# A change to a kernel

A Trainium2 kernel in Tile for eight cores. Each change is traced through the code before it is run; then its result is given, and at the end why.

## The inputs

From the reference program:

~~~python
D_MODEL = 1024
BATCH = 1
SEQ = 256
DEPTH = 2
HEAD_DIM = 64
ROT_DIM = HEAD_DIM // 4
ROPE_THETA = 500000.0
QBLOCK = 128
EPS = 1e-6
MLA_HEADS = 8
MLA_Q_RANK = 256
MLA_KV_RANK = 128
MLA_NOPE = 64
MLA_ROPE = 32
MLA_V = 64
DIL_GROUPS = ((128, 1), (512, 4), (2048, 16))
DIL_HEADS = 4
DSA_HEADS = 8
IDX_HEADS = 8
IDX_DIM = 64
TOPK_MAX = 256
IN_SIZES = (MLA_Q_RANK, MLA_KV_RANK, MLA_ROPE,
            3 * DIL_HEADS * HEAD_DIM, 3 * DIL_HEADS * HEAD_DIM, 3 * DIL_HEADS * HEAD_DIM,
            DSA_HEADS * HEAD_DIM, HEAD_DIM, HEAD_DIM, IDX_HEADS * IDX_DIM, IDX_DIM, IDX_HEADS)
C_IN = sum(IN_SIZES)
N_BRANCH = 3
N_GROUPS = 4
EXPERTS_PER_GROUP = 8
N_EXPERTS = N_GROUPS * EXPERTS_PER_GROUP
TOP_K_SUB = 2
D_EXPERT = 256
kernel_name = "hybrid_mla_dilated_dsa_hmoe_deepnorm"
F32 = jnp.float32
_drawn_inputs = setup_float32
def setup_float32(seed: int = 0) -> dict:
    key = jax.random.key(0)
    ks = jax.random.split(key, 24)
    L, D = DEPTH, D_MODEL
    beta = (8 * DEPTH) ** -0.25
    def nrm(k, shape, scale):
        return jax.random.normal(k, shape, F32) * scale
    return {
        "x": nrm(ks[0], (BATCH, SEQ, D), 1.0),
        "w_in": nrm(ks[1], (L, D, C_IN), D ** -0.5),
        "q_norm_g": 1.0 + nrm(ks[2], (L, MLA_Q_RANK), 0.01),
        "w_uq": nrm(ks[3], (L, MLA_Q_RANK, MLA_HEADS * (MLA_NOPE + MLA_ROPE)), MLA_Q_RANK ** -0.5),
        "kv_norm_g": 1.0 + nrm(ks[4], (L, MLA_KV_RANK), 0.01),
        "w_ukv": nrm(ks[5], (L, MLA_KV_RANK, MLA_HEADS * (MLA_NOPE + MLA_V)), MLA_KV_RANK ** -0.5),
        "w_gate": nrm(ks[6], (L, D, N_BRANCH * D), D ** -0.5),
        "b_gate": nrm(ks[7], (L, N_BRANCH * D), 0.01),
        "w_a": nrm(ks[8], (L, MLA_HEADS * MLA_V, D), beta * (MLA_HEADS * MLA_V) ** -0.5),
        "w_b": nrm(ks[9], (L, DIL_HEADS * HEAD_DIM, D), beta * (DIL_HEADS * HEAD_DIM) ** -0.5),
        "w_c": nrm(ks[10], (L, DSA_HEADS * HEAD_DIM, D), beta * (DSA_HEADS * HEAD_DIM) ** -0.5),
        "w_o": nrm(ks[11], (L, D, D), beta * D ** -0.5),
        "ln1_g": 1.0 + nrm(ks[12], (L, D), 0.01),
        "ln1_b": nrm(ks[13], (L, D), 0.01),
        "w_group": nrm(ks[14], (L, D, N_GROUPS), D ** -0.5),
        "b_group": nrm(ks[15], (L, N_GROUPS), 0.01),
        "w_sub": nrm(ks[16], (L, D, N_EXPERTS), D ** -0.5),
        "b_sub": nrm(ks[17], (L, N_EXPERTS), 0.01),
        "w1": nrm(ks[18], (L, N_EXPERTS, D, D_EXPERT), D ** -0.5),
        "w3": nrm(ks[19], (L, N_EXPERTS, D, D_EXPERT), D ** -0.5),
        "w2": nrm(ks[20], (L, N_EXPERTS, D_EXPERT, D), beta * D_EXPERT ** -0.5),
        "ln2_g": 1.0 + nrm(ks[21], (L, D), 0.01),
        "ln2_b": nrm(ks[22], (L, D), 0.01),
    }
def setup_float32(seed=0):
    import zlib
    import numpy as np
    out = dict(_drawn_inputs(seed))
    spreads = {}
    factors = {'q_norm_g': 8.0,
     'kv_norm_g': 8.0,
     'b_gate': 8.0,
     'ln1_g': 3.029,
     'ln1_b': 2.994,
     'b_group': 7.02,
     'b_sub': 8.0,
     'ln2_g': 3.394,
     'ln2_b': 3.534}
    for name, (base, spread) in spreads.items():
        noise = np.random.default_rng([zlib.crc32(name.encode()), seed]).standard_normal(out[name].shape)
        drawn = base * np.exp(spread * noise) if base else spread * noise
        out[name] = jnp.asarray(drawn.astype(out[name].dtype))
    for name, factor in factors.items():
        out[name] = (out[name] * factor).astype(out[name].dtype)
    return out
def setup_inputs():
    return {k: jnp.asarray(v).astype(jnp.bfloat16) for k, v in setup_float32(0).items()}
~~~

## The kernel

This version passes the check below. Parts that the changes do not touch are left out, as marked.

~~~python
import numpy as np
import ml_dtypes
from concourse import mybir
import concourse.bass as bass
from concourse.expressions import smin, smax
G = [list(range(8))]
AF = mybir.ActivationFunctionType
OP = mybir.AluOpType
AX = mybir.AxisListType
BF = mybir.dt.bfloat16
F16 = mybir.dt.float16
F32 = mybir.dt.float32
ALPHA = 4.0 ** 0.25
NEG = -1.0e30
SENT = -3.0e38
EPS = 1e-6
K = 1024
ORDER = """
J M J P M J P P J M C C G M M G X M G M M D S M L k2 M D M S D M S k1 B B B
"""
DEEP = 1
NEWTON = 0
CORES = ("core_a", "core_b", "hbm")
def input_shard_spec():
    return {
        "w_gate": (None, None, CORES),
        "b_gate": (None, CORES),
        "w1": (None, CORES, None, None),
        "w3": (None, CORES, None, None),
        "w2": (None, CORES, None, None),
    }
def rope_tables():
    t = np.arange(256, dtype=np.float64)
    inv_p = 500000.0 ** (-np.arange(0, 16, 2, dtype=np.float64) / 16)
    inv_m = 500000.0 ** (-np.arange(0, 32, 2, dtype=np.float64) / 32)
    ap = t[:, None] * inv_p[None]
    am = t[:, None] * inv_m[None]
    return np.cos(ap), np.sin(ap), np.cos(am), np.sin(am)
def build_tables():
    cp, sp, cm, sm = rope_tables()
    itab = np.zeros((128, 2, 256))
    for p in range(128):
        d = p % 64
        f = d % 8
        itab[p, 0] = cp[:, f] if d < 16 else 1.0
        if d < 16:
            itab[p, 1] = -sp[:, f] if d < 8 else sp[:, f]
    kk = np.arange(256)
    masks = np.zeros((8, 128, 4, 256), np.float32)
    for c in range(8):
        q = 32 * c + np.arange(128) % 32
        d = q[:, None] - kk[None]
        masks[c, :, 0] = np.where(d >= 0, 0, NEG)
        masks[c, :, 1] = np.where((d >= 0) & (d <= 128), 0, NEG)
# ... lines 55 to 74 left out
    for pp in range(128):
        dd = pp % 32
        f = dd % 16
        ctab[pp, 0] = cm[:, f]
        ctab[pp, 1] = -sm[:, f] if dd < 16 else sm[:, f]
    cols["ktab"] = ctab.reshape(128, 512)
    cols["krt"] = np.concatenate([ctab[0:32, 0], ctab[0:32, 1], np.zeros((64, 256))])
# ... lines 82 to 88 left out
def kernel(tc, ins, outs):
# ... lines 90 to 103 left out
    with es:
        cst = es.enter_context(tc.sbuf_pool(name="cst", bufs=1))
        wp2 = es.enter_context(tc.sbuf_pool(name="wp2", bufs=1))
        wp1 = es.enter_context(tc.sbuf_pool(name="wp1", bufs=1))
        act = es.enter_context(tc.sbuf_pool(name="act", bufs=1))
        reg = es.enter_context(tc.sbuf_pool(name="reg", bufs=1))
        tmp = es.enter_context(tc.sbuf_pool(name="tmp", bufs=1))
# ... lines 111 to 113 left out
        def ps(name, dt=F32, n=512):
            return psp.tile([128, n], dt, name=name, tag="mm")
        def ps2(name):
            return psa.tile([128, 1024], F32, name=name, tag="acc")
        xn = reg.tile([128, 2, 1024], BF, name="xn", offset=0)
        nc.sync.dma_start(out=xn[:], in_=ins["x"][0].rearrange("(a p) d -> p a d", p=128))
        cc = cst.tile([128, const_np.shape[1]], F16, name="cc")
        nc.sync.dma_start(out=cc[:], in_=d_const[:, :])
        def C(k):
            o, n = off[k]
            return cc[:, o:o + n]
        W = [dict(), dict()]
        chain = []
        touched = {}
        def bulk(o, i):
            d = nc.sync.dma_start(out=o, in_=i)
            if len(chain) > DEEP:
                tc.add_manual_dep(d.ins, chain[-1 - DEEP].ins.name, mybir.DependencyInfo(mybir.DependencyClass.Sync, mybir.DependencyReason.DATA), reason="pacing")
            chain.append(d)
        def touch(dst, src):
            if src is not None and touched.get(id(src), 0) <= DEEP:
                touched[id(src)] = touched.get(id(src), 0) + 1
                nc.gpsimd.tensor_copy(dst, src)
        def load_proj(l, gate=None):
            win = wp2.tile([128, 8, 384], BF, name="win")
            touch(win[0:1, 0, 0:1], gate)
            src = ins["w_in"][l].rearrange("(k p) c -> p k c", p=128)
            bulk(win[:, :, 0:256], src[:, :, bass.ds(qstart, 256)])
            bulk(win[:, :, 256:384], src[:, :, bass.ds(vstart, 128)])
            W[l]["win"] = win
        def load_idx(l, gate=None):
            wx = wp2.tile([128, 8, 712], BF, name="wx")
            touch(wx[0:1, 0, 0:1], gate)
            bulk(wx[:], ins["w_in"][l].rearrange("(k p) c -> p k c", p=128)[:, :, 3232:3944])
            W[l].update(wx=wx)
        def prep_idx(l):
            wx = W[l]["wx"]
            wik = wp2.tile([128, 8, 2, 2, 64], BF, name="wik")
            for i, c in ((1, 640), (0, 0)):
                for j in range(2):
                    nc.gpsimd.tensor_copy(wik[:, :, i, j, :], wx[:, :, c:c + 64])
            W[l].update(wik=wik)
            wl = W[l]["wl"]
            nc.gpsimd.tensor_copy(wl[:, :, 416:432], wl[:, :, 400:416])
            nc.gpsimd.tensor_copy(wl[:, :, 432:448], wl[:, :, 384:400])
        def load_gate(l, gate=None):
            wg = wp2.tile([128, 8, 384], BF, name="wg")
            touch(wg[0:1, 0, 0:1], gate)
            bulk(wg[:], ins["w_gate"][l].rearrange("(k p) c -> p k c", p=128))
            W[l].update(wg=wg)
        def load_mla(l, gate=None):
            wl = wp2.tile([128, 8, 448], BF, name="wl")
            touch(wl[0:1, 0, 0:1], gate)
            bulk(wl[:, :, 0:416], ins["w_in"][l].rearrange("(k p) c -> p k c", p=128)[:, :, 0:416])
            wuq = wp1.tile([128, 2, 768], BF, name="wuq")
            touch(wuq[0:1, 0, 0:1], gate)
            bulk(wuq[:], ins["w_uq"][l].rearrange("(k p) c -> p k c", p=128))
            wukv = wp1.tile([128, 1024], BF, name="wukv")
            touch(wukv[0:1, 0:1], gate)
            bulk(wukv[:], ins["w_ukv"][l])
            W[l].update(wl=wl, wuq=wuq, wukv=wukv)
        def prep_mla(l):
            wl, wuq, wukv = (W[l][n_] for n_ in ("wl", "wuq", "wukv"))
            wkv = wp2.tile([128, 2, 8, 64], BF, name="wkv")
            wk = wukv[:].rearrange("p (h s d) -> p h s d", h=8, s=2)
            for j in range(2):
                nc.gpsimd.tensor_copy(wkv[:, j], wk[:, :, j, :])
            psX = ps("psX", BF, 1024)
            for m in range(4):
                nc.tensor.transpose(psX[:, m * 128:(m + 1) * 128], wkv[:, 0, 2 * m:2 * m + 2].rearrange("p h d -> p (h d)"), identb[:])
            wkT = wp2.tile([128, 4, 128], BF, name="wkT")
            nc.any.tensor_copy(wkT[:].rearrange("p m d -> p (m d)"), psX[:, 0:512])
            wqn = wp2.tile([128, 2, 8, 64], BF, name="wqn")
            wqr = wp2.tile([128, 2, 2, 8, 32], BF, name="wqr")
            wq = wuq[:].rearrange("p k (h d) -> p k h d", h=8)
            nc.gpsimd.tensor_copy(wqn[:], wq[:, :, :, 0:64])
            nc.gpsimd.tensor_copy(wqr[:, 0], wq[:, :, :, 64:96])
            nc.gpsimd.tensor_copy(wqr[:, 1, :, :, 0:16], wq[:, :, :, 80:96])
            nc.gpsimd.tensor_copy(wqr[:, 1, :, :, 16:32], wq[:, :, :, 64:80])
            W[l].update(wkv=wkv, wkT=wkT, wqn=wqn, wqr=wqr)
        def load_router(l, gate=None):
            wr = wp2.tile([128, 8, 36], BF, name="wr")
            br = wp2.tile([32, 36], BF, name="br")
            touch(wr[0:1, 0, 0:1], gate)
            touch(wr[0:1, 0, 4:5], gate)
            touch(br[0:1, 0:1], gate)
            touch(br[0:1, 4:5], gate)
            nc.sync.dma_start(out=wr[:, :, 0:4], in_=ins["w_group"][l].rearrange("(k p) c -> p k c", p=128))
            nc.sync.dma_start(out=wr[:, :, 4:36], in_=ins["w_sub"][l].rearrange("(k p) c -> p k c", p=128))
            nc.sync.dma_start(out=br[:, 0:4], in_=ins["b_group"][l:l + 1].to_broadcast([32, 4]))
            nc.sync.dma_start(out=br[:, 4:36], in_=ins["b_sub"][l:l + 1].to_broadcast([32, 32]))
            W[l].update(wr=wr, br=br)
        def load_out(l, gate=None):
            wabc = wp1.tile([128, 10, 1024], BF, name="wabc")
            wo = wp1.tile([128, 8, 1024], BF, name="wo")
            for k, (a, b) in {"w_a": (0, 4), "w_b": (4, 6), "w_c": (6, 10)}.items():
                touch(wabc[0:1, a, 0:1], gate)
                bulk(wabc[:, a:b], ins[k][l].rearrange("(k p) c -> p k c", p=128))
            for h in range(2):
                touch(wo[0:1, 4 * h, 0:1], gate)
                bulk(wo[:, 4 * h:4 * h + 4], ins["w_o"][l, 512 * h:512 * h + 512].rearrange("(k p) c -> p k c", p=128))
            W[l].update(wabc=wabc, wo=wo)
        def load_moe13(l, gate=None):
            w1 = wp1.tile([128, 4, 8, 256], BF, name="w1")
            w3 = wp1.tile([128, 4, 8, 256], BF, name="w3")
            for e in range(4):
                touch(w1[0:1, e, 0, 0:1], gate)
                touch(w3[0:1, e, 0, 0:1], gate)
                bulk(w1[:, e], ins["w1"][l, e].rearrange("(k p) c -> p k c", p=128))
                bulk(w3[:, e], ins["w3"][l, e].rearrange("(k p) c -> p k c", p=128))
            W[l].update(w1=w1, w3=w3)
        def load_moe2(l, gate=None):
            w2 = wp1.tile([128, 4, 2, 1024], BF, name="w2")
            for e in range(4):
                touch(w2[0:1, e, 0, 0:1], gate)
                bulk(w2[:, e], ins["w2"][l, e].rearrange("(k p) c -> p k c", p=128))
            W[l].update(w2=w2)
        identb = cst.tile([128, 128], BF, name="identb")
        nc.vector.tensor_copy(identb[:], C("ident"))
        load_idx(0)
        wz = cst.tile([128, 512], BF, name="wz")
# ... lines 235 to 238 left out
        mk = cst.tile([128, 4, 256], BF, name="mk")
        nc.sync.dma_start(out=mk[:], in_=d_mask[bass.ds(pid128, 128)].rearrange("p (a t) -> p a t", a=4))
        eye = cst.tile([128, 128], F32, name="eye")
        nc.sync.dma_start(out=eye[:], in_=d_eye[:, :])
        load_router(0)
        vb = cst.tile([128, 128], BF, name="vb")
        nc.vector.memset(vb[:], 0.0)
        nc.gpsimd.dma_start(out=vb[64:70, :], in_=ins["b_gate"][:, :].flatten().rearrange("(a p) -> a p", p=128))
        nc.gpsimd.dma_start(out=vb[70:74, :], in_=ins["q_norm_g"][:, :].flatten().rearrange("(a p) -> a p", p=128))
        nc.gpsimd.dma_start(out=vb[74:76, :], in_=ins["kv_norm_g"][:, :])
        for j, k in enumerate(("ln1_g", "ln1_b", "ln2_g", "ln2_b")):
            nc.gpsimd.dma_start(out=vb[16 * j:16 * j + 16, :], in_=ins[k][:, :].flatten().rearrange("(a p) -> a p", p=128))
        onesD = cst.tile([128, 3, 128], F32, name="onesD")
        nc.vector.memset(onesD[:, 0], 1.0 / 1024)
        nc.vector.memset(onesD[:, 1], 1.0 / 256)
        nc.vector.memset(onesD[:, 2], 1.0 / 128)
        ones32 = cst.tile([32, 128], F16, name="ones32")
        nc.vector.memset(ones32[:], 1.0)
        QBd = cst.tile([128, 3, 256], F16, name="QBd")
        QBc = cst.tile([128, 2, 128], F16, name="QBc")
        QBi = cst.tile([128, 2, 128], F16, name="QBi")
        QBq = cst.tile([128, 2, 4, 2, 32], F16, name="QBq")
        rep = cst.tile([64, 128], F32, name="rep")
        nc.vector.tensor_scalar(rep[:], C("delta")[0:64], 0.0, None, OP.is_gt)
        for t_ in (QBd, QBc, QBi, QBq):
            nc.gpsimd.memset(t_[:], 0.0)
        xg = act.tile([128, 8, 256], F16, name="xg")
        for a in range(2):
# ... lines 267 to 270 left out
        x16 = act.tile([128, 8, 32], F16, name="x16")
        nc.vector.tensor_copy(x16[:], xg[:, :, bass.ds(pid32, 32)])
        ax = act.tile([128, 8, 32], F32, name="ax")
        nc.vector.tensor_scalar(ax[:], xg[:, :, bass.ds(pid32, 32)], ALPHA, None, OP.mult)
        vps = ps("vps", BF, 1024)
        nc.tensor.transpose(vps[:, 0:128], vb[:], identb[:])
        pv = cst.tile([128, 128], F32, name="pv")
        nc.vector.tensor_copy(pv[:], vps[:, 0:128])
        hb = cst.tile([128, 6], F32, name="hb")
        nc.vector.tensor_scalar(hb[:], pv[:, 64:70], 0.5, None, OP.mult)
        def bcast(o, i, how, pat):
            with tc.collective(replica_groups=G, shared_outs=[o], sems=1) as c:
                inc = c.remote_dma_broadcast_einops(o, i, remote_sem=c.sems[0], **{how: pat})
                c.wait_inc(c.sems[0], inc, acquire=[o])
        def gather_x(x16):
            xg_ = act.tile([128, 8, 256], F16, name="xg")
            bcast(xg_[:].rearrange("p t (r c) -> p t r c", r=8), x16[:], "repeat", "R p t c -> S p t R c")
            return xg_
        I32 = mybir.dt.int32
        def rsqrt(v, n, name, eng):
            y = tmp.tile([128, n], F32, name="rsy" + name)
            t = tmp.tile([128, n], F32, name="rst" + name)
            eng.tensor_scalar(t[:].bitcast(I32), v.bitcast(I32), 1, None, OP.logical_shift_right)
            eng.tensor_scalar(y[:].bitcast(I32), t[:].bitcast(I32), -1.0, float(0x5F3759DF), OP.mult, OP.add)
            for _ in range(2):
                eng.scalar_tensor_tensor(t[:], y[:], -0.5, v, OP.mult, OP.mult)
                eng.tensor_mul(t[:], t[:], y[:])
                eng.scalar_tensor_tensor(y[:], t[:], 1.5, y[:], OP.add, OP.mult)
            return y
        def layer_norm(rr, goff, boff, l, after):
            nc.scalar.activation(rr[:, 1], rr[:, 0], AF.Square)
            red = tmp.tile([128, 2, 32], F32, name="red")
            for j in range(2):
                nc.vector.tensor_reduce(red[:, j], rr[:, j].rearrange("p t c -> p c t"), AX.X, OP.add)
            keep(3)
            sp_ = ps("lnps")
            nc.tensor.matmul(sp_[:, 0:64], lhsT=onesD[:, 0], rhs=red[:].rearrange("p a c -> p (a c)"), start=True, stop=True)
            keep(after)
            mu = tmp.tile([128, 32], F32, name="mu")
            nc.vector.tensor_copy(mu[:], sp_[:, 0:32])
            msq = tmp.tile([128, 32], F32, name="msq")
            nc.vector.tensor_mul(msq[:], mu[:], mu[:])
            var = tmp.tile([128, 32], F32, name="var")
            nc.vector.scalar_tensor_tensor(var[:], sp_[:, 32:64], EPS, msq[:], OP.add, OP.subtract)
            rstd = rsqrt(var[:], 32, "l", nc.vector)
            xc = reg.tile([128, 8, 32], F32, name="xc", offset=25 * K)
            nc.gpsimd.tensor_sub(xc[:], rr[:, 0], mu[:].unsqueeze(1).to_broadcast([128, 8, 32]))
            nc.gpsimd.tensor_mul(xc[:], xc[:], pv[:, goff + 8 * l:goff + 8 * l + 8].unsqueeze(2).to_broadcast([128, 8, 32]))
            nc.vector.tensor_mul(xc[:], xc[:], rstd[:].unsqueeze(1).to_broadcast([128, 8, 32]))
            bb = pv[:, boff + 8 * l:boff + 8 * l + 8].unsqueeze(2).to_broadcast([128, 8, 32])
            x16 = act.tile([128, 8, 32], F16, name="x16")
            nc.vector.tensor_add(x16[:], xc[:], bb)
            xo = act.tile([128, 8, 32], F32, name="xo")
            nc.vector.tensor_add(xo[:], xc[:], bb)
            ax_ = act.tile([128, 8, 32], F32, name="ax")
            nc.scalar.mul(ax_[:], xo[:], ALPHA)
            return x16, xo, ax_
        def softmax2(psS, name, dt=F16):
            nm = tmp.tile([128, 2], F32, name="nm" + name, tag="nm")
            nc.vector.tensor_reduce(nm[:], psS, AX.X, OP.max, negate=True)
            P = reg.tile([128, 2, 256], dt, name="P" + name, offset=20 * K if name == "a" else 24 * K)
            sm = tmp.tile([128, 2], F32, name="sm" + name, tag="sm")
            for q in range(2):
                nc.scalar.activation(P[:, q], psS[:, q], AF.Exp, bias=nm[:, q:q + 1], accum_out=sm[:, q:q + 1])
            rs = tmp.tile([128, 2], F32, name="rs" + name, tag="rs")
            nc.vector.reciprocal(rs[:], sm[:])
            for q in range(2):
                nc.vector.tensor_scalar(P[:, q], P[:, q], rs[:, q:q + 1], None, OP.mult)
            return P
        def transposed(P, name, dt=F16):
            psT = ps("psT" + name, dt, 512)
            idn = C("ident") if dt == F16 else eye[:]
            for q in range(2):
                for k in range(2):
                    nc.tensor.transpose(psT[:, (2 * q + k) * 128:(2 * q + k + 1) * 128], P[:, q, k * 128:(k + 1) * 128], idn)
            PT = reg.tile([128, 2, 2, 128], dt, name="PT" + name, offset=22 * K if name == "a" else 25 * K)
            nc.scalar.copy(PT[:].rearrange("p q k c -> p (q k c)"), psT[:, 0:512])
            return PT
        warm = psw.tile([128, 512], F32, name="warm")
        def keep(n):
            for _ in range(n):
                nc.tensor.matmul(warm[:], lhsT=identb[:], rhs=wz[:], start=True, stop=True)
        own = bass.ds(pid32, 32)
        hs = [slice(0, 64), slice(64, 128)]
        def input_proj(l, xg, x16):
            win = W[l]["win"]
            P4 = act.tile([128, 512], F16, name="P4")
            pp = ps("pproj")
            for i in range(2):
                for k in range(8):
                    nc.tensor.matmul(pp[:, i * 256:(i + 1) * 256], lhsT=win[:, k, i * 128:(i + 1) * 128], rhs=xg[:, k], start=(k == 0), stop=(k == 7))
            A16 = reg.tile([128, 512], F16, name="A16", offset=16 * K)
            nc.scalar.copy(A16[:], pp[:])
            yield
            pv_ = ps("pv")
            for i in range(2):
                for k in range(8):
                    nc.tensor.matmul(pv_[:, i * 128:(i + 1) * 128], lhsT=xg[:, k, i * 128:(i + 1) * 128], rhs=win[:, k, 256:384], start=(k == 0), stop=(k == 7))
            V4 = act.tile([128, 2, 128], F16, name="V4")
            nc.scalar.copy(V4[:].rearrange("p k d -> p (k d)"), pv_[:, 0:256])
            VA = reg.tile([128, 8, 2, 128], F16, name="VA", offset=8 * K)
            bcast(VA[:].rearrange("p r k d -> p r (k d)"), V4[:].rearrange("p k d -> p (k d)"), "repeat", "R p f -> S p R f")
            yield
            pr = ps("prot")
            nc.tensor.matmul(pr[:], lhsT=C("rot"), rhs=A16[:], start=True, stop=True)
            tt1 = reg.tile([128, 512], F16, name="tt1", offset=17 * K)
            tt2 = reg.tile([128, 512], F16, name="tt2", offset=20 * K)
            it = C("itab").rearrange("p (a t) -> p a t", a=2)
            for j, (o, i) in enumerate(((tt1, A16), (tt2, pr))):
                nc.vector.tensor_mul(o[:].rearrange("p (i t) -> p i t", i=2), i[:].rearrange("p (i t) -> p i t", i=2), it[:, j].unsqueeze(1).to_broadcast([128, 2, 256]))
            nc.vector.tensor_add(P4[:], tt1[:], tt2[:])
            PA = reg.tile([128, 8, 2, 256], F16, name="PA", offset=0)
            bcast(PA[:].rearrange("p r i t -> p r (i t)"), P4[:], "repeat", "R p f -> S p R f")
            R["pa"] = PA[:].rearrange("p r i t -> p (r i) t")
            R["VA"] = VA
            R["pa0"] = PA[0:1, 0, 0, 0:1]
            yield
        def sparse_key(l, xg):
            wik = W[l]["wik"]
            psK = ps("psK")
            for k in range(8):
                nc.tensor.matmul(psK[:, 0:256], lhsT=wik[:, k, 0].rearrange("p a d -> p (a d)"), rhs=xg[:, k], start=(k == 0), stop=(k == 7))
            K16 = reg.tile([128, 256], F16, name="K16", offset=21 * K)
            nc.scalar.copy(K16[:], psK[:, 0:256])
            yield
            psKr = ps("psKr")
            nc.tensor.matmul(psKr[:, 0:256], lhsT=C("rot"), rhs=K16[:], start=True, stop=True)
            it = C("itab").rearrange("p (a t) -> p a t", a=2)
            K1 = reg.tile([128, 256], F16, name="K1", offset=21 * K + 512)
            K2 = reg.tile([128, 256], F16, name="K2", offset=27 * K + 512)
            nc.vector.tensor_mul(K1[:], K16[:], it[:, 0])
            nc.vector.tensor_mul(K2[:], psKr[:, 0:256], it[:, 1])
            ckd = tmp.tile([128, 256], F16, name="ckd")
            nc.vector.tensor_add(ckd[:], K1[:], K2[:])
            R["ckd"] = ckd
            yield
        def gates(l, xg):
            wg = W[l]["wg"]
            Gs = act.tile([128, 8, 3, 32], F32, name="Gs")
            for i in range(3):
                pg = ps("pg")
                for k in range(8):
                    nc.tensor.matmul(pg[:, 0:256], lhsT=wg[:, k, i * 128:(i + 1) * 128],
                                     rhs=xg[:, k], start=(k == 0), stop=(k == 7))
                nc.scalar.activation(Gs[:, :, i, :], pg[:, 0:256].rearrange("p (r c) -> p r c", r=8), AF.Tanh,
                                     bias=hb[:, 3 * l + i:3 * l + i + 1], scale=0.5)
                if i < 2:
                    yield
            GT = act.tile([128, 8, 3, 32], F32, name="GT")
            bcast(GT[:].rearrange("p r i c -> p r (i c)"), Gs[:].rearrange("p s i c -> p s (i c)"), "rearrange", "R p S f -> S p R f")
            R["GT"] = GT
            yield
        def indexer(l, xg, x16):
            wx, wik = W[l]["wx"], W[l]["wik"]
            psJ = ps("psJ")
            for k in range(8):
                nc.tensor.matmul(psJ[:, 0:256], lhsT=wik[:, k, 1].rearrange("p a d -> p (a d)"),
                                 rhs=xg[:, k], start=(k == 0), stop=(k == 7))
            for m in range(4):
                for k in range(8):
                    nc.tensor.matmul(psJ[:, 256 + 32 * m:288 + 32 * m], lhsT=wx[:, k, 128 + 128 * m:256 + 128 * m], rhs=x16[:, k],
                                     start=(k == 0), stop=(k == 7))
            for k in range(8):
                nc.tensor.matmul(psJ[0:8, 384:416], lhsT=wx[:, k, 704:712], rhs=x16[:, k], start=(k == 0), stop=(k == 7))
            J16 = tmp.tile([128, 384], F16, name="J16")
            nc.scalar.copy(J16[:], psJ[:, 0:384])
            iw8 = tmp.tile([8, 32], F16, name="iw8")
            nc.scalar.copy(iw8[:], psJ[0:8, 384:416])
            yield
            psJr = ps("psJr")
            nc.tensor.matmul(psJr[:, 0:384], lhsT=C("rot"), rhs=J16[:], start=True, stop=True)
            it = C("itab").rearrange("p (a t) -> p a t", a=2)
            J1 = reg.tile([128, 384], F16, name="J1", offset=22 * K)
            J2 = reg.tile([128, 384], F16, name="J2", offset=23 * K)
            for j, (o, i) in enumerate(((J1, J16[:]), (J2, psJr[:, 0:384]))):
                nc.vector.tensor_mul(o[:, 0:256], i[:, 0:256], it[:, j])
                nc.vector.tensor_mul(o[:, 256:384].rearrange("p (m c) -> p m c", m=4), i[:, 256:384].rearrange("p (m c) -> p m c", m=4),
                                     it[:, j, own].unsqueeze(1).to_broadcast([128, 4, 32]))
            ik = tmp.tile([128, 256], F16, name="ik")
            nc.vector.tensor_add(ik[:], J1[:, 0:256], J2[:, 0:256])
            for h in range(2):
                nc.vector.tensor_add(QBi[hs[h]].rearrange("p q (m b c) -> p (q m) b c", m=2, b=2)[:, :, h, :],
                                     J1[hs[h], 256:384].rearrange("p (m c) -> p m c", m=4), J2[hs[h], 256:384].rearrange("p (m c) -> p m c", m=4))
            yield
            psI = ps("psI")
            for q in range(2):
                nc.tensor.matmul(psI[:, q * 256:(q + 1) * 256], lhsT=QBi[:, q], rhs=ik[:], start=True, stop=True)
            rel = reg.tile([128, 2, 256], F32, name="rel", offset=24 * K)
            nc.scalar.activation(rel[:].rearrange("p q t -> p (q t)"), psI[:], AF.Relu)
            psW = ps("psW")
            for q in range(2):
                nc.tensor.matmul(psW[:, q * 128:(q + 1) * 128].rearrange("p (h c) -> p h c", h=4), lhsT=C("e8")[0:8, q * 128:(q + 1) * 128],
                                 rhs=iw8[:].unsqueeze(1).to_broadcast([8, 4, 32]), start=True, stop=True)
            iW = tmp.tile([128, 2, 128], F32, name="iW")
            nc.vector.tensor_mul(iW[:], psW[:, 0:256].rearrange("p (q c) -> p q c", q=2),
                                 C("delta").unsqueeze(1).to_broadcast([128, 2, 128]))
            yield
            psS = ps("psS")
            for q in range(2):
                nc.tensor.matmul(psS[:, 0:256], lhsT=iW[:, q], rhs=rel[:, q], start=(q == 0), stop=(q == 1))
            sc = tmp.tile([128, 256], F32, name="sc")
            nc.vector.tensor_add(sc[:], psS[:, 0:256], mk[:, 0])
            m8 = tmp.tile([128, 8], F32, name="m8")
            for it in range(8):
                nc.vector.max(m8[:], sc[:])
                nc.vector.match_replace(sc[:], m8[:], sc[:], SENT)
            sb = tmp.tile([128, 256], BF, name="sb")
            nc.vector.tensor_scalar(sb[:], sc[:], -2.0e38, NEG, OP.is_gt, OP.mult)
            R["sb"] = sb
            yield
        def split(psO, o0, n, OH):
            v = psO[:, 0:n * 64].rearrange("p (m b c) -> p m b c", b=2, c=32)
            for h in range(2):
                nc.scalar.copy(OH[0][hs[h], o0:o0 + n], v[hs[h], :, h, :])
            for h in range(2):
                nc.vector.tensor_sub(OH[1][hs[h], o0:o0 + n], v[hs[h], :, h, :], OH[0][hs[h], o0:o0 + n])
        def mla(l, xg, x16, OH):
            wl = W[l]["wl"]
            psN = ps("psN")
            for k in range(8):
                nc.tensor.matmul(psN[:, 0:256], lhsT=wl[:, k, 256:384], rhs=xg[:, k], start=(k == 0), stop=(k == 7))
            for i in range(2):
                for k in range(8):
                    nc.tensor.matmul(psN[:, 256 + 32 * i:288 + 32 * i], lhsT=wl[:, k, 128 * i:128 * i + 128], rhs=x16[:, k], start=(k == 0), stop=(k == 7))
            lat = reg.tile([128, 320], F32, name="lat", offset=12 * K)
            nc.scalar.copy(lat[:], psN[:, 0:320])
            sq = reg.tile([128, 320], F32, name="sq", offset=26 * K)
            nc.scalar.activation(sq[:], psN[:, 0:320], AF.Square)
            yield
            psG = ps("psG")
            for i in range(2):
                nc.tensor.matmul(psG[:, i:i + 1], lhsT=sq[:, i * 128:(i + 1) * 128], rhs=onesD[:, 2, 0:1], start=True, stop=True)
            for i in range(2):
                nc.tensor.matmul(psG[:, 256:288], lhsT=onesD[:, 1], rhs=sq[:, 256 + 32 * i:288 + 32 * i], start=(i == 0), stop=(i == 1))
            vk = tmp.tile([128, 34], F32, name="vk")
            nc.vector.tensor_scalar(vk[:, 0:2], psG[:, 0:2], EPS, None, OP.add)
            nc.vector.tensor_scalar(vk[:, 2:34], psG[:, 256:288], EPS, None, OP.add)
            rst = rsqrt(vk[:], 34, "k", nc.gpsimd if NEWTON else nc.vector)
            yield
            psR = ps("psR")
            for k in range(8):
                nc.tensor.matmul(psR[0:64, 0:256], lhsT=wl[:, k, 384:448], rhs=xg[:, k], start=(k == 0), stop=(k == 7))
            kr2 = reg.tile([64, 256], F32, name="kr2", offset=13 * K + 256)
            nc.vector.tensor_mul(kr2[:], psR[0:64, 0:256], C("krt")[0:64])
            yield
            psR2 = ps("psR2")
            nc.tensor.matmul(psR2[:, 0:256], lhsT=rep[:], rhs=kr2[:], start=True, stop=True)
            kr = reg.tile([128, 256], F32, name="kr", offset=14 * K + 256)
            nc.scalar.copy(kr[:], psR2[:, 0:256])
            yield
            psG2 = ps("psG2")
            for i in range(2):
                nc.tensor.matmul(psG2[:, i * 128:(i + 1) * 128], lhsT=rst[:, i:i + 1].to_broadcast([128, 128]), rhs=eye[:], start=True, stop=True)
            nq = reg.tile([128, 64], F32, name="nq", offset=15 * K + 256)
            for i in range(2):
                c_ = 70 + 2 * l + i
                nc.vector.scalar_tensor_tensor(nq[:, 32 * i:32 * i + 32], lat[:, 256 + 32 * i:288 + 32 * i], pv[:, c_:c_ + 1], rst[:, 2:34], OP.mult, OP.mult)
            nh = tmp.tile([128, 2, 64], F16, name="nh")
            nc.scalar.copy(nh[:, 0], nq[:])
            nc.vector.tensor_sub(nh[:, 1], nq[:], nh[:, 0])
            ck = tmp.tile([128, 256], F32, name="ck")
            nc.vector.scalar_tensor_tensor(ck[:], lat[:, 0:256], pv[:, 74 + l:75 + l], psG2[:, 0:256], OP.mult, OP.mult)
            yield
            wkv, wkT, wqn, wqr = (W[l][n_] for n_ in ("wkv", "wkT", "wqn", "wqr"))
            psQ = ps("psQ")
            def qmm(o, w):
                n = 0
                for k in range(2):
                    for j in range(2):
                        nc.tensor.matmul(o, lhsT=w[:, k].rearrange("p h d -> p (h d)"), rhs=nh[:, j, 32 * k:32 * k + 32], start=(n == 0), stop=(n == 3))
                        n += 1
# ... lines 542 to 546 left out
            for h in range(2):
                nc.scalar.copy(QBq[hs[h], 0, :, h, :], psQ[hs[h], 0:128].rearrange("p (m c) -> p m c", m=4))
            for h in range(2):
                nc.vector.tensor_sub(QBq[hs[h], 1, :, h, :], psQ[hs[h], 0:128].rearrange("p (m c) -> p m c", m=4), QBq[hs[h], 0, :, h, :])
            yield
            psQA = ps("psQA")
# ... lines 553 to 556 left out
            QA = reg.tile([128, 256], F32, name="QA", offset=19 * K)
            nc.scalar.mul(QA[:], psQA[:, 0:256], sca)
            q1 = tmp.tile([128, 2, 2, 32], F32, name="q1")
# ... lines 560 to 562 left out
            QR = reg.tile([128, 2, 4, 32], F32, name="QR", offset=18 * K)
            for q in range(2):
                nc.vector.scalar_tensor_tensor(QR[:, q], q1[:, 0, q].unsqueeze(1).to_broadcast([128, 4, 32]), sca,
                                               C("bm4").rearrange("p (h c) -> p h c", h=4), OP.mult, OP.mult)
            yield
            psA = ps("psA")
# ... lines 569 to 578 left out
            ckT = tmp.tile([128, 2, 128], F32, name="ckT")
            nc.scalar.copy(ckT[:].rearrange("p k d -> p (k d)"), psCT[:, 0:256])
            yield
            PTa = transposed(Pa, "a", F32)
# ... lines 583 to 587 left out
            ol = tmp.tile([128, 2, 256], F16, name="ol")
            nc.scalar.copy(ol[:, 0], psOl[:, 0:256])
            nc.vector.tensor_sub(ol[:, 1], psOl[:, 0:256], ol[:, 0])
            yield
            psOa = ps("psOa")
            for m in range(4):
                for j in range(2):
                    nc.tensor.matmul(psOa[:, m * 64:(m + 1) * 64], lhsT=wkv[:, 1, 2 * m:2 * m + 2].rearrange("p h d -> p (h d)"),
                                     rhs=ol[:, j, m * 64:(m + 1) * 64], start=(j == 0), stop=(j == 1))
            split(psOa, 0, 4, OH)
            yield
        def dilated(OH):
            pa = R["pa"]
            dq = pa[:, 0:12].rearrange("p (g s) t -> p g s t", g=3)
            for h in range(2):
                nc.gpsimd.tensor_scalar(QBd[hs[h]].rearrange("p g (b c) -> p g b c", c=32)[:, :, h::6, :],
                                        dq[hs[h], :, 0:2, own], 0.125, None, OP.mult)
            psD = ps2("psD")
            for g in range(3):
                o = psD[:, g * 256:(g + 1) * 256]
                nc.tensor.matmul(o, lhsT=identb[:], rhs=mk[:, 1 + g], start=True, stop=False)
                nc.tensor.matmul(o, lhsT=QBd[:, g, 0:128], rhs=pa[:, 4 * g + 2], start=False, stop=False)
                nc.tensor.matmul(o, lhsT=QBd[:, g, 128:256], rhs=pa[:, 4 * g + 3], start=False, stop=True)
            nmd = tmp.tile([128, 1], F32, name="nmd")
            nc.vector.tensor_reduce(nmd[:], psD[:, 0:768], AX.X, OP.max, negate=True)
            Pd = reg.tile([128, 768], F16, name="Pd", offset=27 * K + 512)
            smd = tmp.tile([128, 1], F32, name="smd")
            nc.scalar.activation(Pd[:], psD[:, 0:768], AF.Exp, bias=nmd[:], accum_out=smd[:])
            rsd = tmp.tile([128, 1], F32, name="rsd")
            nc.vector.reciprocal(rsd[:], smd[:])
            nc.vector.tensor_scalar(Pd[:], Pd[:], rsd[:], None, OP.mult)
            yield
            psTd = ps("psTd", F16, 1024)
            for j in range(6):
                nc.tensor.transpose(psTd[:, j * 128:(j + 1) * 128], Pd[:, j * 128:(j + 1) * 128], C("ident"))
            PTd = reg.tile([128, 6, 128], F16, name="PTd", offset=29 * K)
            nc.scalar.copy(PTd[:].rearrange("p j c -> p (j c)"), psTd[:, 0:768])
            yield
            VA = R["VA"]
            psOd = ps("psOd")
            for m in range(2):
                for j in range(6):
                    nc.tensor.matmul(psOd[:, m * 64:(m + 1) * 64], lhsT=VA[:, 2 * (j // 2) + m, j % 2],
                                     rhs=PTd[:, j, m * 64:(m + 1) * 64], start=(j == 0), stop=(j == 5))
            split(psOd, 4, 2, OH)
            yield
        def sparse(OH):
            pa = R["pa"]
            ckd = R["ckd"]
            for h in range(2):
                nc.gpsimd.tensor_scalar(QBc[hs[h]].rearrange("p q (m b c) -> p (q m) b c", m=2, b=2)[:, :, h, :],
                                        pa[hs[h], 12:16, own], 0.125, None, OP.mult)
            vs = tmp.tile([128, 2, 2, 64], F16, name="vs")
            nc.gpsimd.tensor_copy(vs[:], R["VA"][:, 6, :, 64:128].unsqueeze(2).to_broadcast([128, 2, 2, 64]))
            psC = ps("psC")
            for q in range(2):
                o = psC[:, q * 256:(q + 1) * 256]
                nc.tensor.matmul(o, lhsT=identb[:], rhs=mk[:, 0], start=True, stop=False)
                nc.tensor.matmul(o, lhsT=QBc[:, q], rhs=ckd[:], start=False, stop=False)
                nc.tensor.matmul(o, lhsT=identb[:], rhs=R["sb"][:], start=False, stop=True)
            Pc = softmax2(psC[:].rearrange("p (q t) -> p q t", q=2), "c")
            yield
            PTc = transposed(Pc, "c")
            yield
            psOc = ps("psOc")
            for q in range(2):
                for k in range(2):
                    nc.tensor.matmul(psOc[:, q * 128:(q + 1) * 128], lhsT=vs[:, k].rearrange("p a d -> p (a d)"), rhs=PTc[:, q, k], start=(k == 0), stop=(k == 1))
            split(psOc, 6, 4, OH)
            yield
        def branches(l, OH):
            wabc = W[l]["wabc"]
            kt = [(0, 4), (4, 6), (6, 10)]
            m3 = reg.tile([128, 3, 256], F32, name="m3", offset=16 * K)
            R["m3"] = m3
            g = R["GT"][:].rearrange("p r i c -> p (r i) c")
            for n, b in enumerate((1, 0, 2)):
                psB = ps("psB%d" % b)
                for j in range(2):
                    for t in range(8):
                        for kk in range(*kt[b]):
                            nc.tensor.matmul(psB[:, t * 32:(t + 1) * 32], lhsT=wabc[:, kk, t * 128:(t + 1) * 128],
                                             rhs=OH[j][:, kk], start=(t == 0 and kk == kt[b][0] and j == 0), stop=(t == 7 and kk == kt[b][1] - 1 and j == 1))
                nc.vector.scalar_tensor_tensor(m3[:, n].rearrange("p (t c) -> p t c", t=8), g[:, 8 * b:8 * b + 8], 1.0,
                                               psB[:, 0:256].rearrange("p (t c) -> p t c", t=8), OP.add, OP.mult)
                if n:
                    nc.vector.tensor_add(m3[:, 0], m3[:, 0], m3[:, n])
                yield
        PE = mybir.EngineType.PE
        with tc.manual_schedule(engines={PE}):
            R = {}
            for l in range(2):
                prep_idx(l)
                OH = [act.tile([128, 10, 32], F16, name="OH%d" % j) for j in range(2)]
                gens = dict(P=input_proj(l, xg, x16), J=indexer(l, xg, x16), M=mla(l, xg, x16, OH), G=gates(l, xg),
                            C=sparse_key(l, xg), D=dilated(OH), S=sparse(OH), B=branches(l, OH))
                def loads():
                    load_out(l, R["pa0"])
                    load_moe13(l, R["pa0"])
                for step in ORDER.split():
                    if step == "L":
                        loads()
                    elif step == "X":
                        prep_mla(l)
                    elif step[0] == "k":
                        keep(int(step[1:]))
                    else:
                        if step == "M":
                            with tc.high_priority():
                                next(gens[step], None)
                        else:
                            next(gens[step], None)
                wr32 = wp2.tile([128, 8, 36], F32, name="wr32")
                nc.gpsimd.tensor_copy(wr32[:], W[l]["wr"][:])
                wo, m3 = W[l]["wo"], R["m3"]
                mT = [reg.tile([128, 256], F16, name="mT%d" % j, offset=19 * K + 512 * j) for j in range(2)]
                nc.scalar.copy(mT[0][:], m3[:, 0])
                nc.vector.tensor_sub(mT[1][:], m3[:, 0], mT[0][:])
                psM = ps("psM")
                for j in range(2):
                    for t in range(8):
                        for k in range(8):
                            nc.tensor.matmul(psM[:, t * 32:(t + 1) * 32], lhsT=wo[:, k, t * 128:(t + 1) * 128], rhs=mT[j][:, k * 32:(k + 1) * 32],
                                             start=(t == 0 and k == 0 and j == 0), stop=(t == 7 and k == 7 and j == 1))
                rr = reg.tile([128, 2, 8, 32], F32, name="rr", offset=23 * K)
                nc.vector.scalar_tensor_tensor(rr[:, 0], psM[:, 0:256].rearrange("p (t c) -> p t c", t=8), 0.5, ax[:], OP.mult, OP.add)
                x16, xo, ax = layer_norm(rr, 0, 16, l, 16)
                xg = gather_x(x16)
                wr, br = wr32, W[l]["br"]
                psL = ps("psL")
                for k in range(8):
                    nc.tensor.matmul(psL[0:32, 0:36], lhsT=xo[:, k], rhs=wr[:, k], start=(k == 0), stop=(k == 7))
                keep(3)
                w1, w3 = W[l]["w1"], W[l]["w3"]
                hT = reg.tile([128, 8, 256], F16, name="hT", offset=0)
                def experts(e0, e1):
                    for e in range(e0, e1):
                        for f in range(2):
                            ph = ps("ph")
                            for j, w in enumerate((w1, w3)):
                                for k in range(8):
                                    nc.tensor.matmul(ph[:, j * 256:(j + 1) * 256],
                                                     lhsT=w[:, e, k, f * 128:(f + 1) * 128], rhs=xg[:, k], start=(k == 0), stop=(k == 7))
                            tha = reg.tile([128, 256], F16, name="tha", offset=26 * K + 512 * f)
                            nc.scalar.activation(tha[:], ph[:, 0:256], AF.Tanh, scale=0.5)
                            u = reg.tile([128, 256], F32, name="u", offset=27 * K + 1024 * f)
                            nc.vector.scalar_tensor_tensor(u[:], tha[:], 1.0, ph[:, 0:256], OP.add, OP.mult)
                            nc.vector.tensor_mul(hT[:, 2 * e + f], u[:], ph[:, 256:512])
                lg = tmp.tile([32, 36], F32, name="lg")
                nc.vector.tensor_add(lg[:], psL[0:32, 0:36], br[:])
                gm = tmp.tile([32, 1], F32, name="gm")
                nc.vector.tensor_reduce(gm[:], lg[:, 0:4], AX.X, OP.max)
                gd = tmp.tile([32, 4], F32, name="gd")
                nc.vector.tensor_scalar(gd[:], lg[:, 0:4], gm[:], None, OP.subtract)
                gn = tmp.tile([32, 4], F32, name="gn")
                nc.vector.tensor_scalar(gn[:], gd[:], 0.0, NEG, OP.is_lt, OP.mult)
                sub = tmp.tile([32, 32], F32, name="sub")
                nc.vector.tensor_add(sub[:].rearrange("p (g e) -> p g e", g=4), lg[:, 4:36].rearrange("p (g e) -> p g e", g=4),
                                     gn[:].unsqueeze(2).to_broadcast([32, 4, 8]))
                ge = tmp.tile([32, 4], F32, name="ge")
                gs = tmp.tile([32, 1], F32, name="gs")
                nc.scalar.activation(ge[:], gd[:], AF.Exp, accum_out=gs[:])
                s8 = tmp.tile([32, 8], F32, name="s8")
                nc.vector.max(s8[:], sub[:])
                dv = tmp.tile([32, 1], F32, name="dv")
                nc.vector.tensor_sub(dv[:], s8[:, 0:1], s8[:, 1:2])
                gp = tmp.tile([32, 1], F32, name="gp")
                nc.vector.reciprocal(gp[:], gs[:])
                th = tmp.tile([32, 1], F32, name="th")
                nc.scalar.activation(th[:], dv[:], AF.Tanh, scale=0.5)
                wt = tmp.tile([32, 2], F32, name="wt")
                nc.vector.tensor_scalar(wt[:, 0:1], th[:], 0.25, 0.25, OP.mult, OP.add)
                nc.vector.tensor_scalar(wt[:, 1:2], th[:], -0.25, 0.25, OP.mult, OP.add)
                nc.vector.tensor_scalar(wt[:], wt[:], gp[:], None, OP.mult)
                c1 = tmp.tile([32, 32], F32, name="c1")
                nc.vector.tensor_scalar(c1[:], sub[:], s8[:, 0:1], wt[:, 0:1], OP.is_equal, OP.mult)
                c2 = tmp.tile([32, 32], F32, name="c2")
                nc.vector.tensor_scalar(c2[:], sub[:], s8[:, 1:2], wt[:, 1:2], OP.is_equal, OP.mult)
                c3 = tmp.tile([32, 32], F16, name="c3")
                nc.vector.tensor_add(c3[:], c1[:], c2[:])
                cd = reg.tile([32, 32, 32], F16, name="cd", offset=20 * K)
# ... lines 769 to 771 left out
                cs = reg.tile([128, 8, 128], F16, name="cs", offset=12 * K)
                for h in range(2):
                    nc.tensor.matmul(psE[:, h * 512:(h + 1) * 512], lhsT=ones32[:], rhs=cd[:, 16 * h:16 * h + 16].rearrange("p e c -> p (e c)"), start=True, stop=True)
                    nc.scalar.copy(cs[:, 4 * h:4 * h + 4].rearrange("p s f -> p (s f)"), psE[:, h * 512:(h + 1) * 512])
                cwr = reg.tile([128, 8, 4, 32], F16, name="cwr", offset=14 * K)
                bcast(cwr[:].rearrange("p r e c -> p r (e c)"), cs[:], "rearrange", "R p S f -> S p R f")
# ... lines 778 to 787 left out
                for e in range(4):
                    for f in range(2):
                        v = hT[:, 2 * e + f].rearrange("p (r c) -> p r c", r=8)
                        nc.gpsimd.tensor_mul(v, v, cwr[:, :, e, :])
                YR = []
                for y in range(2):
                    Y = reg.tile([128, 8, 4, 32], F16, name="Y%d" % y, offset=(4 + 2 * y) * K)
                    for t2 in range(2):
                        py = ps("py")
                        for t in range(2):
                            c0 = (4 * y + 2 * t2 + t) * 128
                            for ef in range(8):
                                nc.tensor.matmul(py[:, t * 256:(t + 1) * 256], lhsT=w2[:, ef // 2, ef % 2, c0:c0 + 128],
                                                 rhs=hT[:, ef], start=(ef == 0), stop=(ef == 7))
                        nc.scalar.copy(Y[:, :, 2 * t2:2 * t2 + 2, :].rearrange("p s t c -> p t s c"), py[:].rearrange("p (t s c) -> p t s c", t=2, s=8))
                    yr = reg.tile([128, 8, 128], F16, name="YR%d" % y, offset=(8 + 2 * y) * K)
                    bcast(yr[:], Y[:].rearrange("p s t c -> p s (t c)"), "rearrange", "R p S f -> S p R f")
# ... lines 805 to 810 left out
                rr = reg.tile([128, 2, 8, 32], F32, name="rr", offset=23 * K)
                nc.vector.tensor_add(rr[:, 0], psF[:, 0:256].rearrange("p (t c) -> p t c", t=8), ax[:])
                x16, xo, ax = layer_norm(rr, 32, 48, l, 22 if l == 0 else 16)
                if l == 0:
                    xg = gather_x(x16)
# ... lines 816 to 818 left out
        ob = act.tile([32, 1024], BF, name="ob")
        for h in range(2):
            (nc.vector.tensor_copy if h else nc.scalar.copy)(ob[:, h * 512:(h + 1) * 512], psZ[h][0:32, :])
        OB = reg.tile([32, 8, 1024], BF, name="OB", offset=0)
        bcast(OB[:], ob[:], "repeat", "R p f -> S p R f")
        nc.sync.dma_start(out=out[0].rearrange("(r p) d -> p r d", p=32), in_=OB[:])
~~~

## The check

Each version is built for the chip and then run in the instruction-level simulator with its race detector on. The run must end, and the outputs must be finite and agree with the reference within bounds. A version can fail by a data race, a semaphore race, a deadlock, NaN or inf, wrong values, a read of memory that it has not written, or a refusal by the build. The simulator fills memory that was never written with NaN and refuses most reads of bytes that still belong to an earlier tile. Tile gives a tile its slot at its first write; tiles of one tag take their slots in the order in which the code first writes them, while other ready work may be reordered; a deadlock over slots is found when the kernel is built.

## Change 1, to the kernel above

~~~diff
--- before.py
+++ after.py
@@ -19,7 +19,7 @@
 J M J P M J P P J M C C G M M G X M G M M D S M L k2 M D M S D M S k1 B B B
 """
 DEEP = 1
-NEWTON = 0
+NEWTON = 1
 CORES = ("core_a", "core_b", "hbm")
 def input_shard_spec():
     return {
~~~

### Trace

1. The diff has one hunk. `NEWTON = 0` becomes `NEWTON = 1`. The only printed reader is `rst = rsqrt(vk[:], 34, "k", nc.gpsimd if NEWTON else nc.vector)` in `mla`. It touches `vk`, `rsyk` and `rstk`, each [128, 34] F32 in pool `tmp` with one slot, and moves eight instructions per layer from VectorE to GpSimd. No shape, PSUM bank, tag or offset changes. `layer_norm` still passes `nc.vector`.

2. Which instructions move? Two are `tensor_scalar` on int32 views. The loop runs twice, and each trip issues `scalar_tensor_tensor`, `tensor_mul`, `scalar_tensor_tensor`. That gives 2 + 2 × 3 = 8 per layer, 16 for the two layers.

3. Does any moved operand lie in PSUM, which GpSimd cannot access (the Trainium skill, PSUM page)? The two reads of `psG` go into `vk` by `nc.vector.tensor_scalar(vk[:, 0:2], psG[:, 0:2], EPS, ...)` and the matching line for `vk[:, 2:34]`. Both stay on `nc.vector`. `v` is `vk[:]`, and `y` and `t` come from `tmp.tile`. All are SBUF, so the memory rule holds.

4. Are all bytes written before the first read? `vk` columns 0:2 and 2:34 make 34 columns. `t` is written whole by the shift, then `y` whole from `t`. Trip 0 writes `t` from `y` and `v`, squares into `t` with `y`, and updates `y`; trip 1 repeats. `rst[:, i:i + 1]` and `rst[:, 2:34]` are read only after that. Nothing is unwritten.

5. Do the values survive? For v near 1.0 the bits are 0x3F800000, and the shift gives 0x1FC00000. The second step computes 0x5F3759DF − 0x1FC00000 = 0x3F7759DF. In fp32 arithmetic a constant near 1.6e9 rounds to a multiple of 128, so the seed moves by about a hundred units in the last place, a relative error near 1e-5. The seed itself is off by a few percent, and two Newton trips shrink either error. If GpSimd used native integers the seed would only be closer. The sign is right too: y·(1.5 − 0.5·v·y²) is what `t = -0.5·y·v·y` and `(t + 1.5)·y` form.

6. Is each operation legal on GpSimd? The kernel already issues `nc.gpsimd.tensor_scalar(... 0.125, None, OP.mult)` and `nc.gpsimd.tensor_mul`, which settles those forms. `OP.logical_shift_right` on int32 and `scalar_tensor_tensor` have no other printed use on `nc.gpsimd`. The Trainium skill gives exact integer add and general elementwise work for this engine and does not say whether the shift or the two-operator form is refused there. This stays open as a risk of refusal, with no printed line or rule that establishes it.

7. Does anything order the chain? Each step depends on the previous one. Consecutive Pool instructions are no barrier between Q7 cores (the Trainium skill, GPSIMD page); the hazard described there is a read of partitions another core wrote, and the chain's own steps are tile dependencies for which Tile generates semaphores. All eight instructions use partitions 0 to 127 elementwise, so core k reads only its own sixteen. Vector to Pool on `vk`, and Pool to TensorE and Vector on `rst`, are tile dependencies for which Tile generates semaphores.

8. Can slot reuse in layer 1 collide? `rsyk` has one slot. Its layer 0 readers are the `psG2` matmuls and the two `nq` instructions. The first layer 1 write waits for their release. `rstk` and `vk` end with the Pool chain itself. No later allocation in that chain must precede a release, so there is no slot cycle.

9. Can the GpSimd queue deadlock? TensorE is in manual order: `psG2` two `M` steps later waits on `rst`. Earlier GpSimd work written before this step includes `prep_idx` copies, resets and, in layer 1, gated touches; their inputs are loads or earlier TensorE results. `touch(..., R["pa0"])` at `L` and the `QBd` write at `D` are traced after it, and `pa0` comes from `P` steps whose matmuls do not read `rst`. The copies of `prep_mla` need only `wuq` and `wukv`. No printed edge leads from `rst` back to something ahead of it, and all eight cores run the same program, so broadcasts meet their partners.

10. Does sharing the SBUF port with VectorE matter? The lock makes one side wait for a whole instruction; it changes time, not data.

11. Weighing: data, order, slots and numerics close on printed lines. The riskiest new access is the int32 view of `vk` read on GpSimd, closed for data by the two `nc.vector.tensor_scalar(vk...)` writes and the tile dependency. The remaining doubt is a builder refusal of the shift or of `scalar_tensor_tensor` on GpSimd, possible but unsupported. The forecast is a pass, with refusal as the main alternative.

Verdict before the run: it passes the check (chance of passing: 62 in 100).

### Result

The version was refused by the build.

~~~text
AssertionError: tensor_scalar on nc.gpsimd: op0=logical_shift_right and op1=bypass must each be one of bypass, add, subtract, mult, max, min, is_equal, is_gt, is_ge, is_le, is_lt, the Pool engine's TENSOR_SCALAR op set (neuron-cc: NCC_IXCG966 "Instruction engine check failed (Pool)"; a bit-vector op pair is a Vector-engine-only form there, NCC_IBIR766). not_equal and the bit-vector ops run on nc.vector.tensor_scalar; divide, pow, mod and abs_max on neither engine's tensor_scalar
~~~

## Trying a fix

The message refuses a `tensor_scalar` on `nc.gpsimd` whose op0 is `logical_shift_right`; op1=bypass is in the allowed set. Step 6 left this form open. `NEWTON = 1` makes `mla` pass `nc.gpsimd` as `eng`, and the first instruction of `rsqrt` is the shift of `v.bitcast(I32)` by 1. The next `tensor_scalar` uses `OP.mult` and `OP.add`, both listed. A repair has to issue the shift on VectorE, as the message directs, and leave the rest on `eng`. Changing the one line in `rsqrt` does this and keeps seven of the eight moved instructions on GpSimd. The other printed `nc.gpsimd.tensor_scalar` calls use only `OP.mult`, and `layer_norm` already passes `nc.vector`, so no other printed place has the slip.

~~~diff
--- before.py
+++ after.py
@@ -291,5 +291,5 @@
             y = tmp.tile([128, n], F32, name="rsy" + name)
             t = tmp.tile([128, n], F32, name="rst" + name)
-            eng.tensor_scalar(t[:].bitcast(I32), v.bitcast(I32), 1, None, OP.logical_shift_right)
+            nc.vector.tensor_scalar(t[:].bitcast(I32), v.bitcast(I32), 1, None, OP.logical_shift_right)
             eng.tensor_scalar(y[:].bitcast(I32), t[:].bitcast(I32), -1.0, float(0x5F3759DF), OP.mult, OP.add)
             for _ in range(2):
~~~

The shift now runs on the engine that the message names, and Tile orders its write of `t` before the GpSimd read. In layer 1 the VectorE write waits for the layer 0 chain, which leads nowhere back to it. The main risk is a second refusal that the first one hid: `scalar_tensor_tensor` has no other printed use on GpSimd. The int32 multiply and add with float immediates is a smaller risk. A pass is somewhat likelier than not. Chance of passing: 60 in 100.

The patched version was refused by the build.

~~~text
ValueError: I-353: Engine Pool is invalid for TensorScalarPtr instruction. Must be DVE. A scalar_tensor_tensor runs only on the Vector engine (DVE), and the compiler refuses the program. Use nc.vector.scalar_tensor_tensor
~~~

### A second try, on top of the first

The shift's refusal is gone; the new message names another instruction that it hid. It says a `scalar_tensor_tensor` runs only on the Vector engine, and that Pool is invalid for it. In `rsqrt` the loop issues two per trip through `eng`, which `mla` sets to `nc.gpsimd`: the one with -0.5 and the one with 1.5. Over two trips that is four per call. A repair has to form the same values with instructions that Pool accepts. Moving the four to `nc.vector` would leave little of the change, so each is split: a `tensor_scalar` with `OP.mult` or `OP.add`, both in the first message's list, then a `tensor_mul`, a form already used on `nc.gpsimd`. The other printed calls of `scalar_tensor_tensor` are on `nc.vector`.

~~~diff
--- before.py
+++ after.py
@@ -294,7 +294,9 @@
             eng.tensor_scalar(y[:].bitcast(I32), t[:].bitcast(I32), -1.0, float(0x5F3759DF), OP.mult, OP.add)
             for _ in range(2):
-                eng.scalar_tensor_tensor(t[:], y[:], -0.5, v, OP.mult, OP.mult)
+                eng.tensor_scalar(t[:], y[:], -0.5, None, OP.mult)
+                eng.tensor_mul(t[:], t[:], v)
                 eng.tensor_mul(t[:], t[:], y[:])
-                eng.scalar_tensor_tensor(y[:], t[:], 1.5, y[:], OP.add, OP.mult)
+                eng.tensor_scalar(t[:], t[:], 1.5, None, OP.add)
+                eng.tensor_mul(y[:], t[:], y[:])
             return y
         def layer_norm(rr, goff, boff, l, after):
~~~

Each trip now forms y·(-0.5)·v·y, adds 1.5 and multiplies by y, the same operations in the same order, with five instructions instead of three. `t` is free to hold the sum, since the next trip rewrites it whole. No tile is added, and `layer_norm` gets the same split on VectorE. Left over is the seed's int32 multiply and add on GpSimd, which could be refused or converted differently; its operations are in the listed set, so a pass is likely. Chance of passing: 84 in 100.

The patched version passed the check.

The run confirms that the build accepts the patched version and its outputs agree within bounds; it was not run on a chip. The patch cures the fault: no form the builder refuses on GpSimd remains. Per `mla` call it gives up the shift, which stays on VectorE, and the fused form, so eleven instructions run on GpSimd. The split also adds four instructions to each `layer_norm` call, although the fused form was legal there. No other printed place needs mending.

## Why change 1 failed

Two rules of the builder decide the case. A bit-vector operator in `tensor_scalar` belongs to VectorE; GpSimd accepts only the operators that the first message lists, among them `OP.mult`, `OP.add` and every comparison but `not_equal`. The fused two-operator form with a second tensor is a VectorE instruction whatever its operators are. The second refusal stayed hidden because the build stopped at the shift. In the kernel before the change, `NEWTON = 0` chose `nc.vector` in `mla`, and `layer_norm` passed it directly, so the engine argument protected both forms.

On a chip. The build refuses this version, so no program exists and nothing reaches a chip.

The trace in hindsight. Step 6 named both forms that the builder refuses and left them open; step 11 then called refusal "possible but unsupported" and forecast a pass. That let an unanswered legality question count as legal. The printed code gave a warning: the other `nc.gpsimd.tensor_scalar` calls use `OP.mult` with `None`, and each printed `scalar_tensor_tensor` outside `rsqrt` is on `nc.vector`. The flag stood at 0 in the passing kernel, so that kernel never exercised the GpSimd path. The Trainium skill describes a raw-bit mode, shifts included, on its page of VectorE's scalar operands, which was a further hint; certainty needed the builder's rules.

Step 5 says the rounded constant moves the seed by about a hundred units in the last place. The constant 0x5F3759DF ends in 0xDF, which is 95 modulo 128, so rounding the constant alone moves it by 33. The conclusion that two Newton trips absorb it stands. Step 9 places `psG2` two `M` steps after `rst`; `rst` is formed in the second `M` step and `psG2` in the fifth, so it is three steps later, which does not change that step's conclusion. Its list of earlier GpSimd work is not complete: it leaves out the `nc.gpsimd.dma_start` loads of `vb`, and before the layer 1 chain the code also writes, among other things, layer 0's copies, `QBd` and `QBc` writes, `layer_norm` operations and `hT` multiplies on GpSimd. None of these reads layer 1's `rst`, so the conclusion stands here too.

To carry over. When a change moves an instruction from `nc.vector` to `nc.gpsimd`, check that GpSimd has the instruction at all, then check each operator against its set, bit-vector operators first. A form with no other use on that engine counts towards a refusal by the build, and one refusal can hide the next.
